# A change to a kernel

A Trainium2 kernel in Tile. Each change is traced through the code before it is run; then its result is given, and at the end why.

## The inputs

From the reference program:

~~~python
D_MODEL = 1024
BATCH = 1
SEQ = 1024
DEPTH = 2
CHUNK = 64
Q_BLOCK = 128
N_EVEN = (DEPTH + 1) // 2
N_ODD = DEPTH // 2
MLA_HEADS = 8
MLA_Q_LORA = 384
MLA_KV_LORA = 256
MLA_NOPE = 64
MLA_ROPE = 32
MLA_V = 64
SB_HEADS = 8
SB_HEAD_DIM = 64
SB_W = SB_HEADS * SB_HEAD_DIM
AB_WIDTH = MLA_HEADS * MLA_V + SB_W
AB_IN = MLA_Q_LORA + MLA_KV_LORA + MLA_ROPE + 3 * SB_W + AB_WIDTH
DIFF_HEADS = 8
DIFF_HEAD_DIM = 64
DIFF_QK = DIFF_HEADS * 2 * DIFF_HEAD_DIM
DIFF_WIDTH = DIFF_HEADS * 2 * DIFF_HEAD_DIM
DIFF_IN = 2 * DIFF_QK + 2 * DIFF_WIDTH
REL_BUCKETS = 32
REL_MAX_DIST = 128
ROPE_THETA = 10000.0
NORM_EPS = 1e-6
SUBLN_EPS = 1e-5
NEG_INF = -1e30
kernel_name = 'hybrid_mla_stickbreak_diffattn_encoder'
_drawn_inputs = setup_inputs
def setup_inputs(seed: int = 0) -> dict:
    key = jax.random.key(seed)
    ks = jax.random.split(key, 24)
    nrm = lambda k, shape, s: jax.random.normal(k, shape, jnp.float32) * s
    D = D_MODEL
    return {
        'x': nrm(ks[0], (BATCH, SEQ, D), 1.0),
        'c': nrm(ks[1], (BATCH, D), 1.0),
        'pos_offset': (jax.random.randint(ks[2], (BATCH,), 0, 64) * CHUNK).astype(jnp.int32),
        'rel_bias_table': nrm(ks[3], (REL_BUCKETS, DIFF_HEADS), 0.5),
        'ada_w': nrm(ks[4], (DEPTH, D, 3 * D), D ** -0.5),
        'ada_b': nrm(ks[5], (DEPTH, 3 * D), 0.01),
        'norm_g': 1.0 + nrm(ks[6], (DEPTH, D), 0.01),
        'final_g': 1.0 + nrm(ks[7], (D,), 0.01),
        'ab_w_in': nrm(ks[8], (N_EVEN, D, AB_IN), D ** -0.5),
        'ab_q_norm_g': 1.0 + nrm(ks[9], (N_EVEN, MLA_Q_LORA), 0.01),
        'ab_kv_norm_g': 1.0 + nrm(ks[10], (N_EVEN, MLA_KV_LORA), 0.01),
        'ab_w_uq': nrm(ks[11], (N_EVEN, MLA_Q_LORA, MLA_HEADS * (MLA_NOPE + MLA_ROPE)), MLA_Q_LORA ** -0.5),
        'ab_w_ukv': nrm(ks[12], (N_EVEN, MLA_KV_LORA, MLA_HEADS * (MLA_NOPE + MLA_V)), MLA_KV_LORA ** -0.5),
        'ab_w_out': nrm(ks[13], (N_EVEN, AB_WIDTH, D), AB_WIDTH ** -0.5),
        'dif_w_in': nrm(ks[14], (N_ODD, D, DIFF_IN), D ** -0.5),
        'dif_lam_q1': nrm(ks[15], (N_ODD, DIFF_HEAD_DIM), 0.1),
        'dif_lam_k1': nrm(ks[16], (N_ODD, DIFF_HEAD_DIM), 0.1),
        'dif_lam_q2': nrm(ks[17], (N_ODD, DIFF_HEAD_DIM), 0.1),
        'dif_lam_k2': nrm(ks[18], (N_ODD, DIFF_HEAD_DIM), 0.1),
        'dif_subln_g': 1.0 + nrm(ks[19], (N_ODD, 2 * DIFF_HEAD_DIM), 0.01),
        'dif_w_out': nrm(ks[20], (N_ODD, DIFF_WIDTH, D), DIFF_WIDTH ** -0.5),
    }
def setup_inputs(seed=0):
    import zlib
    import numpy as np
    out = dict(_drawn_inputs(seed))
    spreads = {}
    factors = {'ada_b': 4.59,
     'norm_g': 8.0,
     'final_g': 34.347,
     'ab_q_norm_g': 8.0,
     'ab_kv_norm_g': 8.0,
     'dif_lam_q1': 4.693,
     'dif_lam_k1': 6.304,
     'dif_lam_q2': 4.985,
     'dif_lam_k2': 8.0,
     'dif_subln_g': 64.0,
     'rel_bias_table': 3.043}
    for name, (base, spread) in spreads.items():
        noise = np.random.default_rng([zlib.crc32(name.encode()), seed]).standard_normal(out[name].shape)
        drawn = base * np.exp(spread * noise) if base else spread * noise
        out[name] = __import__('jax').numpy.asarray(drawn.astype(out[name].dtype))
    for name, factor in factors.items():
        out[name] = (out[name] * factor).astype(out[name].dtype)
    return out
~~~

## The kernel

This version passes the check below. Parts that the changes do not touch are left out, as marked.

~~~python
import math
from contextlib import ExitStack
import numpy as np
import concourse.bass as bass
import concourse.tile as tile
from concourse import mybir
from concourse.masks import make_identity
from concourse._compat import with_exitstack
F32 = mybir.dt.float32
F32R = mybir.dt.float32r
BF16 = mybir.dt.bfloat16
I32 = mybir.dt.int32
AF = mybir.ActivationFunctionType
ALU = mybir.AluOpType
AX = mybir.AxisListType
PSUM = bass.MemoryType.PSUM
DRAM = bass.MemoryType.DRAM
P = 128
D = 1024
S = 1024
KC = D // P
NT = S // P
NB_AB = 22
NEG = -1e30
ORDER = (4, 0, 5, 1, 6, 2, 7, 3)
ORDER_SEQ = (0, 1, 4, 2, 3, 5, 6, 7)
LAM_INIT = 0.8 - 0.6 * math.exp(-0.3)
NREL = 1152
NZB = 4
VB0 = 2
EH = "pool"
EL = "pool"
N_FILL = (3, 3, 2, 3, 2, 3, 4, 4)
QB1 = 3
N_AHEAD = ((0, "vs", 1), (1, "zt", 2), (2, "w_st", 2), (3, "w_st", 2))
SC = "aava"
WLO = ("vec", "vec", "vec", "pool", "pool")
PT1 = 3
MFT = (2, 3)
ZB1 = 2
INV_FREQ = (
# ... lines 42 to 46 left out
BUCKET_STARTS = (
# ... lines 48 to 52 left out
def _two_pi_parts():
    rest = 2.0 * math.pi
    parts = []
    for _ in range(3):
        m, e = math.frexp(rest)
        part = math.ldexp(math.floor(m * 1024.0) / 1024.0, e)
        parts.append(part)
        rest -= part
    parts.append(rest)
    return parts
@with_exitstack
def kernel_body(ctx, tc, a, out):
    nc = tc.nc
    mm = nc.tensor.matmul
    def dma(dst, src):
        dst = dst.bitcast(F32) if dst.dtype == F32R else dst
        src = src.bitcast(F32) if src.dtype == F32R else src
        return nc.sync.dma_start(dst, src)
    const = ctx.enter_context(tc.tile_pool(name="const", bufs=1))
    wpool = ctx.enter_context(tc.tile_pool(name="wpool", bufs=2))
    rpool = ctx.enter_context(tc.tile_pool(name="rpool", bufs=16))
    dram = ctx.enter_context(tc.tile_pool(name="dram", bufs=1, space=DRAM))
    ps_s = ctx.enter_context(tc.tile_pool(name="ps_s", bufs=3, space=PSUM))
    ps_t = ctx.enter_context(tc.tile_pool(name="ps_t", bufs=2, space=PSUM))
    ps_v = ctx.enter_context(tc.tile_pool(name="ps_v", bufs=1, space=PSUM))
    ps_d = ctx.enter_context(tc.tile_pool(name="ps_d", bufs=2, space=PSUM))
    def res(name, dt=F32R):
        return rpool.tile([P, S], dt, name=name, tag="res")
    def s_bank():
        return ps_s.tile([P, 512], F32, name="sc", tag="sc")
    def t_bank():
        return ps_t.tile([P, 512], F32, name="tr", tag="tr")
    def v_bank():
        return ps_v.tile([P, 512], F32, name="pv", tag="pv")
    def d_bank():
        return ps_d.tile([P, 512], F32, name="psd", tag="psd")
    zs_d = dram.tile([4, P, S], F32, name="zs_d")
    yh_d = [dram.tile([8, P, S], F32, name=f"yh{i}_d") for i in range(2)]
    yl_d = [dram.tile([8, P, S], F32, name=f"yl{i}_d") for i in range(2)]
    cqh_d = dram.tile([3, P, S], F32, name="cqh_d")
    cql_d = dram.tile([3, P, S], F32, name="cql_d")
    ckh_d = dram.tile([2, P, S], F32, name="ckh_d")
    ckl_d = dram.tile([2, P, S], F32, name="ckl_d")
    tq_d = dram.tile([2, P, S], F32, name="tq_d")
    rq_d = dram.tile([NT, P], F32, name="rq_d")
    rkv_d = dram.tile([NT, P], F32, name="rkv_d")
    krot_d = dram.tile([P, S], F32, name="krot_d")
    xp_d = dram.tile([S, D], F32, name="xp_d")
    x1_d = dram.tile([S, D], F32, name="x1_d")
    rel_r = dram.tile([8, NREL], F32, name="rel_r")
    rel_d = dram.tile([8, 24, NREL], F32, name="rel_d")
    rin_d = dram.tile([8, NT, P], F32, name="rin_d")
    rst_d = dram.tile([8, NT, P], F32, name="rst_d")
    gate_d = dram.tile([2, D], F32, name="gate_d")
    smalls = const.tile([P, 82], F32, name="smalls")
# ... lines 108 to 110 left out
    identf = const.tile([P, P], F32, name="identf")
    make_identity(nc, identf)
    identb = const.tile([P, P], BF16, name="identb")
    make_identity(nc, identb)
    ones_sq = const.tile([P, P], F32, name="ones_sq")
    nc.gpsimd.memset(ones_sq, 1.0)
    ones = ones_sq[:, 0:1]
    mask_sb = const.tile([P, P], BF16, name="mask_sb")
# ... lines 119 to 121 left out
    mask_ch = const.tile([P, P], BF16, name="mask_ch")
    nc.gpsimd.memset(mask_ch, 0.0)
    nc.gpsimd.memset(mask_ch[0:64, 64:128], NEG)
    modc = [const.tile([P, 16], F32, name=f"modc{i}") for i in range(2)]
    gsc = [const.tile([P, 8], F32, name=f"gsc{i}") for i in range(2)]
    c_act = const.tile([P, 8], F32, name="c_act")
    neglam = const.tile([P, 1], F32, name="neglam")
    subgl = const.tile([P, 1], F32, name="subgl")
    def sub(eng, out_, x_, y_):
        return (nc.vector if eng == "vec" else nc.gpsimd).tensor_tensor(out_, x_, y_, op=ALU.subtract)
    def split(hi, lo, src, eng_hi="act", eng_lo="vec"):
        if eng_hi == "act":
            nc.scalar.copy(hi, src)
        else:
            (nc.vector if eng_hi == "vec" else nc.gpsimd).tensor_copy(hi, src)
        return sub(eng_lo, lo, src, hi.bitcast(F32))
    def wprep(src, n=1024, eng_hi="act", eng_lo="pool", alloc=None):
        st = wpool.tile([P, 1024], F32, name="w_st", tag="w_st")
        dma(st[:, :n], src)
        alloc = alloc or (lambda name: wpool.tile([P, 1024], F32R, name=name, tag=name))
        hi, lo = alloc("w_hi"), alloc("w_lo")
        split(hi[:, :n], lo[:, :n], st[:, :n], eng_hi, eng_lo)
        return hi[:, :n], lo[:, :n]
    def mm3(ps, sh, sl, mh, ml, start, stop):
        mm(ps, sh, mh, start=start, stop=False)
        mm(ps, sh, ml, start=False, stop=False)
        mm(ps, sl, mh, start=False, stop=stop)
    def dense_fm(w, rhs, evac, bank=None):
        wh, wl = (t.rearrange("p (k c) -> p k c", c=P) for t in w)
        nk = len(rhs)
        for half in range(2):
            ps = (bank or d_bank)()
            sl = slice(half * 512, half * 512 + 512)
            for k in range(nk):
                mm3(ps, wh[:, k, :], wl[:, k, :], rhs[k][0][:, sl], rhs[k][1][:, sl], k == 0, k == nk - 1)
            evac(ps, half, sl)
    def rstd_cols(pool, ss, n, scale, eps, name, extra=None, bufs=2):
        h, r, t = (pool.tile([P, n], F32, name=name + x, tag=name + x, bufs=bufs) for x in "hrt")
        if extra is None:
            nc.vector.tensor_scalar(h, ss, scale, eps, op0=ALU.mult, op1=ALU.add)
        else:
            nc.vector.scalar_tensor_tensor(t, extra, eps, extra, op0=ALU.mult, op1=ALU.mult)
            nc.vector.scalar_tensor_tensor(h, ss, scale, t, op0=ALU.mult, op1=ALU.add)
        ri = r.bitcast(I32)
        nc.vector.tensor_scalar(ri, h.bitcast(I32), 1, None, op0=ALU.logical_shift_right)
        nc.vector.tensor_scalar(ri, ri, -1, 0x5F3759DF, op0=ALU.mult, op1=ALU.add)
        nc.vector.tensor_scalar(h, h, -0.5, None, op0=ALU.mult)
        for _ in range(3):
            nc.vector.tensor_mul(t, r, r)
            nc.vector.tensor_mul(t, t, h)
            nc.vector.scalar_tensor_tensor(r, t, 1.5, r, op0=ALU.add, op1=ALU.mult)
        return r
    def row_out(pool, cols, n, dst, bank):
        tr = bank()
        nc.tensor.transpose(tr[0:n, 0:P], cols, identf)
        row = pool.tile([16, P], F32, name="row", tag="row", bufs=2)
        nc.vector.tensor_copy(row[0:n], tr[0:n, 0:P])
        dma(dst, row[0:n])
    def row_bc(src, n):
        o = src.rearrange("(o t) p -> o (t p)", o=1)
        if src.shape[0] == NT:
            return o.to_broadcast([n, S])
        return o.rearrange("o (b x) -> o b x", b=2).to_broadcast([n, 2, 256])
    def cols_bc(dg, cols, bank):
        ps = bank()
        for n in range(4):
            sl = slice(n * P, n * P + P)
            nc.vector.tensor_scalar(dg[:, sl], identf, cols[:, n:n + 1], None, op0=ALU.mult)
            mm(ps[:, sl], ones_sq, dg[:, sl], start=True, stop=True)
        return ps
    def row_sums(tile_of, nt, bank):
        ps = bank()
        for t in range(nt):
            mm(ps[:, t:t + 1], tile_of(t), ones, start=True, stop=True)
        return ps[:, 0:nt]
    def modulate(pool, hT, layer, k, sl, src, eng_hi, eng_lo, tag="hf", bufs=3):
        hf = pool.tile([P, 512], F32, name="hf", tag=tag, bufs=bufs)
        nc.scalar.activation(hf, src, AF.Identity, scale=gsc[layer][:, k:k + 1], bias=modc[layer][:, k:k + 1])
        return split(hT[k][0][:, sl], hT[k][1][:, sl], hf, eng_hi, eng_lo)
    def mod_finish(layer):
        nc.vector.tensor_scalar(gsc[layer], modc[layer][:, 8:16], 1.0, None, op0=ALU.add)
        nc.vector.tensor_mul(gsc[layer], gsc[layer], ng[:, layer * 8:layer * 8 + 8])
    def z_evac(z, func, scale):
        def evac(ps, half, sl):
            nc.scalar.activation(z[:, sl], ps, func, scale=scale)
            if func == AF.Sigmoid:
                nc.vector.tensor_mul(z[:, sl], z[:, sl], ps)
            else:
                nc.vector.scalar_tensor_tensor(z[:, sl], z[:, sl], 1.0, ps, op0=ALU.add, op1=ALU.mult)
        return evac
    def v_evac(vs, scale=None):
        def evac(ps, half, sl):
            if scale is None:
                nc.scalar.copy(vs[:, sl], ps)
            else:
                nc.vector.tensor_mul(vs[:, sl], ps, scale[:, sl])
        return evac
    def v_rows(vs, hi, lo, n):
        for g in range(2):
            tr = t_bank()
            for j in range(4):
                nc.tensor.transpose(tr[:, j * P:(j + 1) * P], vs[:, (4 * g + j) * P:(4 * g + j + 1) * P], identf)
            src = tr.rearrange("p (t e d) -> p t e d", t=4, e=n)
            nc.scalar.copy(hi(g), src)
            sub("vec", lo(g), src, hi(g).bitcast(F32))
    def v_pair(vs, vt):
        v_rows(vs, lambda g: vt[:, 4 * g:4 * g + 4, 0::3, :], lambda g: vt[:, 4 * g:4 * g + 4, 1:3, :], 2)
    def pieces(i):
        L = P * (i + 1)
        if i < 4:
            return [(0, L, max(256, L))]
        return [(0, 512, 512), (512, L - 512, max(256, L - 512))]
    def scores(i, pairs, mask):
        q = slice(i * P, i * P + P)
        got = []
        for lo_, n, nn in pieces(i):
            ps = s_bank()
            diag = mask is not None and lo_ <= i * P < lo_ + n
            for m, (st, mv) in enumerate(pairs):
                mm(ps[:, :nn], st[:, q], mv[:, lo_:lo_ + nn], start=m == 0, stop=not diag and m == len(pairs) - 1)
            if diag:
                mm(ps[:, i * P - lo_:i * P - lo_ + P], identb, mask, start=False, stop=True)
            got.append((ps[:, :n], slice(lo_, lo_ + n)))
        return got
    def transpose_chunk(c, pa, pb):
        tiles = []
        for j in range(c + 1):
# ... lines 249 to 255 left out
            th = pools["pt"].tile([P, 512], F32R, name="pt_h", tag="pt_h")
            tl = pools["pt"].tile([P, 512], F32R, name="pt_l", tag="pt_l")
# ... lines 258 to 262 left out
        return tiles
    def pv_chunk(dst, tiles, passes):
        n = len(tiles)
        for j, tt in enumerate(tiles):
            for m in range(2):
                kb = 2 * j + 1 - m
                ps_ = passes(kb)
                for x, (st, w) in enumerate(ps_):
                    mm(dst, st, tt[w][:, m * 256:m * 256 + 256],
                       start=j == 0 and m == 0 and x == 0,
                       stop=j == n - 1 and m == 1 and x == len(ps_) - 1)
# ... lines 274 to 291 left out
    def w_tile(i):
        if i < 4:
            return pools["pw"].tile([P, 512], F32, name="f0", tag="f0", bufs=2)
        return pools["pw"].tile([P, 1024], F32, name="g0", tag="g0", bufs=3)
    def u_tile(i):
        if i < 4:
            return pools["pu"].tile([P, 514], F32, name="f1", tag="f1", bufs=2)
        return pools["pu"].tile([P, 1026], F32, name="g1", tag="g1", bufs=2)
    def qk_dense(w, hT, b_t, bank=None):
        a_t = pools["qk"].tile([P, S], F32R, name="qk_a", tag="qk_a")
        k_t = pools["qk"].tile([P, S], F32R, name="qk_k", tag="qk_k")
        def evac(ps, half, sl):
            split(a_t[:, sl], k_t[:, sl], ps, "act", "vec")
        dense_fm(w, hT, evac, bank)
        dma(b_t[0:64], k_t[0:64])
        dma(k_t[0:64], a_t[64:128])
        dma(a_t[64:128], a_t[0:64])
        return a_t, b_t, k_t
    def zero_lo(n, pool):
        ts = [pool.tile([P, S], F32R, name=f"qk_b{j}", tag=f"qk_b{j}", bufs=1) for j in range(n)]
        for t_ in ts:
            nc.gpsimd.memset(t_[64:128].bitcast(F32), 0.0)
        return ts
    def half_passes(vt, e):
        st = lambda kb: vt[:, kb, 2 * e:2 * e + 2, :].rearrange("p s d -> p (s d)")
        return lambda kb: [(st(kb), 0), (st(kb), 1)]
    def par_view(ap, par, seq=False):
        if seq:
            return halves(ap[:, 512 * par:512 * par + 512])
        return ap.rearrange("p (b c x) -> p c b x", b=2, c=2)[:, par]
    def halves(ap):
        return ap.rearrange("p (b x) -> p b x", b=2)
    def col(i, seq=False):
        return i if seq else (i // 2) % 2 * 4 + i // 4 * 2 + i % 2
    def put_y(layer, blk, par, y, keep, pool, tag_h, tag_l, bufs):
        if keep is not None:
            split(halves(keep[par][0]), halves(keep[par][1]), y, "act", "vec")
            return
        yh = pool.tile([P, 512], F32R, name="yh", tag=tag_h, bufs=bufs)
        yl = pool.tile([P, 512], F32R, name="yl", tag=tag_l, bufs=bufs)
        split(halves(yh), halves(yl), y, "act", "pool")
        dma(par_view(yh_d[layer][blk], par), halves(yh))
        dma(par_view(yl_d[layer][blk], par), halves(yl))
    def keep_y():
        return [(pools["qk"].tile([P, S], F32R, name="y_h", tag="qk_a")[:, :512],
                 pools["qk"].tile([P, S], F32R, name="y_l", tag="qk_k")[:, :512]) for _ in range(2)]
    def finish_half(pool, pv, par, e, ot, seq=False):
        mine = slice(0, 64) if e == 0 else slice(64, 128)
        other = slice(64, 128) if e == 0 else slice(0, 64)
        cp = pool.tile([P, 512], F32, name="cp", tag="cp", bufs=1)
        nc.scalar.copy(cp[mine], pv[other])
        nc.vector.tensor_tensor(par_view(ot, par, seq)[mine], halves(pv)[mine], halves(cp)[mine], op=ALU.add)
    def load_wo(layer, half, f2s, alloc, gate, eng):
        wo = {}
        for f2 in f2s:
            st = wpool.tile([P, 1024], F32, name="w_st", tag="w_st")
# ... lines 348 to 357 left out
    def load_y(layer, t, f0, n, pool=None):
        yt = []
        for src, nm in ((yh_d[layer], "hi"), (yl_d[layer], "lo")):
            if pool is None:
                y_ = wpool.tile([P, 1024], F32R, name="w_" + nm, tag="w_" + nm)
            else:
                y_ = pool.tile([P, 4 * P], F32R, name="y_" + nm, tag="y_" + nm, bufs=2)
            y_ = y_.rearrange("p (f c) -> p f c", c=P)[:, :n, :]
            dma(y_, src[f0:f0 + n, :, t * P:t * P + P].rearrange("f p c -> p f c"))
            yt.append(y_)
        return {f0 + j: (yt[0][:, j, :], yt[1][:, j, :]) for j in range(n)}
    def rows_of(y2, t, f, seq=False):
        o = col(t, seq) % 4 * P
        return {f: tuple(y_[:, o:o + P] for y_ in y2[col(t, seq) // 4])}
    def cycle_bank():
        cyc[0] += 1
        return (s_bank, s_bank, s_bank, d_bank, d_bank)[cyc[0] % 5]()
    def out_half(ys, wo, fs, x_, xr, bank):
        ps = bank()
        for n, f in enumerate(fs):
            mm3(ps, ys[f][0], ys[f][1], wo[f][0], wo[f][1], n == 0, n == len(fs) - 1)
        nc.vector.tensor_tensor(x_, ps, xr, op=ALU.add)
    def load_gate(pool, layer, half, tag="gate", bufs=1):
        g = pool.tile([P, 512], F32, name="gate", tag=tag, bufs=bufs)
        dma(g, gate_d[layer:layer + 1, half * 512:half * 512 + 512].to_broadcast([P, 512]))
        return g
    pools = {}
    cyc = [0]
    FIN_BANK = (t_bank, s_bank)
    NLD = 6
    hT = [(res(f"h0h{k}"), res(f"h0l{k}")) for k in range(KC)]
    with tc.tile_pool(name="a0", bufs=1, reuse_waits="tile") as a0:
        sgc = a0.tile([P, 8], F32, name="sgc")
        nc.scalar.activation(sgc, c_sb, AF.Sigmoid)
        nc.vector.tensor_mul(c_act, c_sb, sgc)
        cb = a0.tile([P, D], F32, name="cb", tag="cs")
        dma(cb, a["c"].to_broadcast([P, D]))
        csg = a0.tile([P, D], F32, name="csg", tag="junkd")
# ... lines 396 to 398 left out
        def ada_load(k):
            ada_st[k] = a0.tile([P, 2, D], F32, name="ada_st", tag="ld", bufs=NLD)
            return dma(ada_st[k].rearrange("p i d -> p (i d)"), a["ada_t"][k - 1] if k else a["ada_0"])
        def wide(name, tag):
            return a0.tile([P, S], F32, name=name, tag=tag, bufs=4)
        def x_load(g):
            ts = []
            for t in range(4 * g, 4 * g + 4):
                xt = wide("xt", "ab"[g])
                dma(xt, a["x"][t * P:t * P + P, :])
                ts.append(xt)
            return ts
        def x_norm(xts):
            ss = a0.tile([P, 4], F32, name="ss", tag="ss", bufs=2)
            for j, xt in enumerate(xts):
                junk = a0.tile([P, D], F32, name="junk", tag="junk")
                nc.scalar.activation(junk, xt, AF.Square, accum_out=ss[:, j:j + 1])
            rs = rstd_cols(a0, ss, 4, 1.0 / D, 1e-6, "rc")
            for j, xt in enumerate(xts):
                if SC[j] == "a":
                    nc.scalar.activation(xt, xt, AF.Copy, scale=rs[:, j:j + 1])
                else:
                    last = nc.vector.tensor_scalar(xt, xt, rs[:, j:j + 1], None, op0=ALU.mult)
            return last
        def dots(st):
            m = a0.tile([P, 2], F32, name="adm", tag="adm", bufs=4)
            for n in range(2):
                junk = a0.tile([P, D], F32, name="junkd", tag="junkd")
                nc.vector.tensor_tensor_reduce(junk, st[:, n, :], cb, op0=ALU.mult, op1=ALU.add, scale=1.0, scalar=0.0,
                                               accum_out=m[:, n:n + 1])
            return m
        def ada_block(k):
            m = dots(ada_st[k]) if k else a0_ps
            nc.vector.tensor_tensor(modc[0][:, k::8], m, adab[:, k:16:8], op=ALU.add)
            return nc.vector.scalar_tensor_tensor(gsc[0][:, k:k + 1], modc[0][:, 8 + k:9 + k], 1.0, ng[:, k:k + 1],
                                                  op0=ALU.add, op1=ALU.mult)
        def x_mod(g, k, xts, lo):
            tr = t_bank()
            for j in range(4):
                nc.tensor.transpose(tr[:, j * P:(j + 1) * P], xts[j][:, k * P:(k + 1) * P], identf)
            hf = a0.tile([P, 512], F32, name="hf", tag="hf", bufs=3)
            sl = slice(g * 512, g * 512 + 512)
            nc.scalar.activation(hf, tr, AF.Identity, scale=gsc[0][:, k:k + 1], bias=modc[0][:, k:k + 1])
            hi = nc.scalar.copy(hT[k][0][:, sl], hf)
            return sub(lo, hT[k][1][:, sl], hf, hT[k][0][:, sl].bitcast(F32)), hi
        in_a0 = lambda tag, bufs: (lambda t_: (lambda name: t_[:, 0 if name == "w_hi" else 1, :]))(
            a0.tile([P, 2, 1024], F32R, name="wl", tag=tag, bufs=bufs))
        wl = []
        def w_load(b):
            alloc = (lambda name: wpool.tile([P, 1024], F32R, name=name, tag=name)) if b < 2 else \
                in_a0("acc", 1) if b == 2 else in_a0("ld", NLD)
            hi, lo = alloc("w_hi"), alloc("w_lo")
            st = wpool.tile([P, 1024], F32, name="w_st", tag="w_st") if b < 2 else wide("wst", "b")
            dma(st, a["w0"][16 + b])
            split(hi, lo, st, "act", WLO[b])
            wl.append(tuple(t_.rearrange("p (k c) -> p k c", c=P) for t_ in (hi, lo)))
        x0 = x_load(0)
        ada_load(0)
        a0_ps = v_bank()[:, 0:2]
        st0 = ada_st[0].rearrange("p i d -> p (i d)").rearrange("p (k i c) -> p k i c", i=2, c=P)
        for n in range(2):
            for k in range(KC):
                mm(a0_ps[:, n:n + 1], st0[:, k, n, :], c_act[:, k:k + 1], start=k == 0, stop=k == KC - 1)
        normed = x_norm(x0)
        with tc.issue_after(normed.ins):
            known = ada_block(0)
            x_mod(0, 0, x0, "vec")
            with tc.issue_after(known.ins):
                for b in (0, 1):
                    w_load(b)
                ada_load(1)
                for b in (2, 3):
                    w_load(b)
                ada_load(2)
                w_load(4)
        loaded = ada_load(3)
        with tc.issue_after(loaded.ins):
            x1 = x_load(1)
        fb = [s_bank(), s_bank(), s_bank(), d_bank(), d_bank()]
        for k in range(KC):
            if k + 1 < KC:
                known = ada_block(k + 1)
                _, done = x_mod(0, k + 1, x0, "vec")
                if k + 4 < KC:
                    held = ada_load(k + 4)
            if k == 2:
                with tc.issue_after(known.ins), tc.issue_after(done.ins):
                    x_norm(x1)
            for b in range(5):
                mm3(fb[b], wl[b][0][:, k, :], wl[b][1][:, k, :], hT[k][0][:, :512], hT[k][1][:, :512], k == 0, k == KC - 1)
        sqt = {}
        def latent_evac(b, half, ps):
            sl = slice(half * 512, half * 512 + 512)
            if b % 2 == 0:
                sqt[half, b // 2] = wide("lsq", "ab"[half])
            gain, hi_d, lo_d, j = (qg, cqh_d, cql_d, b) if b < 3 else (kvg, ckh_d, ckl_d, b - 3)
            nc.scalar.activation(sqt[half, b // 2][:, b % 2 * 512:b % 2 * 512 + 512], ps, AF.Square)
            lh = a0.tile([P, 512], F32R, name="lat_h", tag="lat_h", bufs=2)
            ll = a0.tile([P, 512], F32R, name="lat_l", tag="lat_l", bufs=2)
            nc.scalar.activation(lh, ps, AF.Copy, scale=gain[:, j:j + 1])
            nc.vector.scalar_tensor_tensor(ll, ps, gain[:, j:j + 1], lh.bitcast(F32), op0=ALU.mult, op1=ALU.subtract)
            dma(hi_d[j][:, sl], lh)
            return dma(lo_d[j][:, sl], ll)
        for k in range(KC):
            ready, _ = x_mod(1, k, x1, "vec")
        for b in range(5):
            latent_evac(b, 0, fb[b])
        for b in range(5):
            ps = (s_bank, d_bank)[b % 2]()
            for k in range(KC):
                mm3(ps, wl[b][0][:, k, :], wl[b][1][:, k, :], hT[k][0][:, 512:], hT[k][1][:, 512:], k == 0, k == KC - 1)
            latent_evac(b, 1, ps)
        with tc.issue_after(ready.ins):
            pos_i = a0.tile([P, 1], I32, name="pos_i")
            dma(pos_i, a["pos"].to_broadcast([P, 1]))
            pos_f = a0.tile([P, 1], F32, name="pos_f")
            nc.vector.tensor_copy(pos_f, pos_i)
            ar = a0.tile([P, S], F32, name="ar", tag="ld", bufs=NLD)
            dma(ar, a["arange"].to_broadcast([P, S]))
            cs = a0.tile([P, S], F32, name="cs", tag="cs")
            nred = a0.tile([P, S], F32, name="nred", tag="junkd")
            nc.vector.tensor_scalar(ar, ar, pos_f, cst[:, 0:1], op0=ALU.add, op1=ALU.mult)
            nc.vector.tensor_scalar(nred, ar, 1.0 / (2.0 * math.pi), cst[:, 1:2], op0=ALU.mult, op1=ALU.add)
            nc.vector.tensor_scalar(nred, nred, 12582912.0, None, op0=ALU.add)
            nc.vector.tensor_scalar(nred, nred, -12582912.0, None, op0=ALU.add)
            for part in _two_pi_parts():
                nc.vector.scalar_tensor_tensor(ar, nred, -part, ar, op0=ALU.mult, op1=ALU.add)
            nc.vector.tensor_scalar(ar, ar, cst[:, 2:3], 3.1415925, op0=ALU.add, op1=ALU.min)
            nc.vector.tensor_scalar(ar, ar, -3.1415925, None, op0=ALU.max)
            nc.scalar.activation(cs, ar, AF.Sin, scale=cst[:, 3:4])
            lamt = a0.tile([P, 4, 64], F32, name="lamt", tag="ld", bufs=NLD)
            dma(lamt.rearrange("p n d -> p (n d)"), a["lam"].to_broadcast([P, 256]))
            lj = a0.tile([P, 2, 64], F32, name="lj")
            nc.vector.tensor_mul(lj, lamt[:, 0::2, :], lamt[:, 1::2, :])
            le = a0.tile([P, 2], F32, name="le")
            nc.vector.reduce_sum(le, lj, axis=AX.X)
            nc.scalar.activation(le, le, AF.Exp)
            nc.vector.tensor_tensor(neglam, le[:, 1:2], le[:, 0:1], op=ALU.subtract)
            nc.vector.tensor_scalar(neglam, neglam, -LAM_INIT, None, op0=ALU.add)
            nc.vector.tensor_scalar(subgl, subg, 0.5 * (1.0 - LAM_INIT), None, op0=ALU.mult)
        tab = a0.tile([32, 8], F32, name="tab")
        dma(tab, a["tab"])
        rows = a0.tile([8, NREL], F32, name="rows", tag="junk")
        for s3 in range(3):
            cl = slice(s3 * 384, s3 * 384 + 384)
            oh = a0.tile([32, 512], F32, name="oh", tag="hf", bufs=3)
            dma(oh[:, :384], a["onehot"][:, cl])
            ps = t_bank()
            mm(ps[0:8, :384], tab, oh[:, :384], start=True, stop=True)
            nc.scalar.mul(rows[:, cl], ps[0:8, :384], 8.0)
        dma(rel_r, rows)
        gt = a0.tile([P, 16], F32, name="gt")
        def ada_rest():
            bias = adab.rearrange("p (i n) -> p i n", n=8)
            for n in range(2):
                dst, b_ = ((gt, bias[:, 2::3, :]), (modc[1], bias[:, 3:5, :]))[n]
                dst = dst.rearrange("p (i n) -> p i n", n=8)
                for k in range(KC):
                    st = a0.tile([P, 2, D], F32, name="ada_st", tag="ld", bufs=NLD)
                    dma(st.rearrange("p i d -> p (i d)"), a["ada_r"][n, k])
                    nc.vector.tensor_tensor(dst[:, :, k], dots(st), b_[:, :, k], op=ALU.add)
                    yield k
        rest = ada_rest()
        def more(n):
            with tc.issue_after(ready.ins):
                for _ in range(n):
                    next(rest, None)
        def latent_norm(b0, n, row_d):
            part = lambda half, b: sqt[half, b // 2][:, b % 2 * 512:b % 2 * 512 + 512]
            for half in range(2):
                for b in range(b0 + 1, b0 + n):
                    nc.gpsimd.tensor_tensor(part(half, b0), part(half, b0), part(half, b), op=ALU.add)
            ss = row_sums(lambda t: part(t // 4, b0)[:, t % 4 * P:t % 4 * P + P], NT, v_bank)
            r = rstd_cols(a0, ss, NT, 1.0 / (n * P), 1e-6, "rl")
            row_out(a0, r, NT, row_d, v_bank)
        krt = wide("krt", "b")
        def kr_evac(ps, half, sl):
            nc.vector.tensor_mul(krt[:, sl], ps, cs[:, sl])
        latent_norm(0, 3, rq_d)
        latent_norm(3, 2, rkv_d)
        rqb = wide("rqb", "b")
        dma(rqb, row_bc(rq_d, P))
        more(3)
        te = wide("te", "a")
        nc.vector.tensor_copy(te[0:64], rqb[0:64])
        nc.vector.tensor_mul(te[64:128], rqb[64:128], cs[64:128])
        dma(tq_d[0], te)
        to = wide("to", "a")
        nc.vector.tensor_mul(to[0:64], rqb[0:64], cs[0:64])
        nc.vector.tensor_copy(to[64:128], rqb[64:128])
        dma(tq_d[1], to)
        with tc.issue_after(held.ins):
            wkr = wprep(a["w0"][21])
        dense_fm(wkr, hT, kr_evac, s_bank)
        more(2)
        krc = wide("krc", "b")
        for qd in range(4):
            o = qd ^ 1
            nc.scalar.copy(krc[32 * qd:32 * qd + 32], krt[32 * o:32 * o + 32])
        nc.gpsimd.tensor_tensor(krt, krt, krc, op=ALU.add)
        dma(krot_d, krt)
        more(2)
        for h in range(8):
            dma(rel_d[h], rel_r[h:h + 1, :].to_broadcast([24, NREL]))
        for b in range(NZB):
            z = wide("zb", "a")
            with tc.issue_after(held.ins):
                wz = wprep(a["w0"][8 + 4 + b])
            dense_fm(wz, hT, z_evac(z, AF.Sigmoid, 1.0), s_bank)
            dma(zs_d[b], z)
            more(4)
        more(16)
        row_out(a0, gt, 16, gate_d.rearrange("i (n p) -> (i n) p", p=P), t_bank)
        mod_finish(1)
    at0 = ExitStack()
    enter = lambda st, name, bufs, side="left": st.enter_context(
        tc.tile_pool(name=name, bufs=bufs, side=side, reuse_waits="tile"))
    pools["qk"] = enter(at0, "qk0", 2, "right")
    qkp = pools["qk"]
    atb = ExitStack()
    pools["pw"] = enter(atb, "pw0", 2)
    pools["pt"] = enter(atb, "pt0", 3)
    yp = enter(atb, "yp0", 2)
    mp = enter(atb, "mp", 1)
    sbp = ExitStack()
    pools["pu"] = enter(sbp, "pu0", 2)
    zp = enter(sbp, "zp0", 2)
    def v_tiles():
        vs = yp.tile([P, S], F32, name="vs", tag="vs", bufs=1)
        vt = yp.tile([P, NT, 4, 64], F32R, name="vt", tag="vt", bufs=VB0)
        return vs, vt
    qb = zero_lo(2, zp)
    for pr in range(4):
        ot = yp.tile([P, S], F32, name="ot", tag="ot", bufs=1)
        vs, vt = v_tiles()
        qk = [qk_dense(wprep(a["w0"][2 * pr]), hT, qb[0])]
        dense_fm(wprep(a["wv0"][pr]), hT, v_evac(vs))
        v_pair(vs, vt)
        zt = zp.tile([P, S], F32, name="zt", tag="zt")
        for e in range(2):
            a_t, b_t, k_t = qk[e]
            def sb_weights(i):
                L = P * (i + 1)
                u, w = u_tile(i), w_tile(i)
                nc.gpsimd.memset(u[:, L:L + 1], 1.0)
                for ps, sl in scores(i, [(a_t, k_t), (b_t, k_t)], mask_sb):
                    nc.scalar.activation(u[:, sl], ps, AF.Sigmoid, scale=-0.125)
                    nc.scalar.activation(w[:, sl], ps, AF.Sigmoid, scale=0.125)
                ur = u[:, 0:L][:, ::-1]
                nc.vector.tensor_tensor_scan(ur, ur, ur, 1.0, op0=ALU.mult, op1=ALU.bypass)
                nc.vector.tensor_mul(w[:, :L], w[:, :L], u[:, 1:L + 1])
                return w
            run_heads(sb_weights, half_passes(vt, e), lambda pv, par: finish_half(yp, pv, par, e, ot))
            if e == 0:
                qk.append(qk_dense(wprep(a["w0"][2 * pr + 1]), hT, qb[1]))
                dense_fm(wprep(a["w0"][8 + pr]), hT, z_evac(zt, AF.Sigmoid, 1.0))
        if pr < 4 - NZB:
            zm = zp.tile([P, S], F32, name="zt", tag="zt")
            dense_fm(wprep(a["w0"][12 + NZB + pr]), hT, z_evac(zm, AF.Sigmoid, 1.0))
            dma(zs_d[NZB + pr], zm)
        nc.gpsimd.tensor_mul(ot, ot, zt)
        for par in range(2):
            put_y(0, 4 + pr, par, par_view(ot, par), None, yp, "yh", "yl", 1)
    sbp.close()
    mla = ExitStack()
    wop = enter(at0, "wop", 4, "right")
    mf = enter(mla, "mf", 1)
    mscale = 96.0 ** -0.5
    ck, cq = [], []
    for b in range(2):
        ck.append((res(f"ckh{b}"), res(f"ckl{b}")))
        dma(ck[b][0], ckh_d[b])
        dma(ck[b][1], ckl_d[b])
    rkv = mp.tile([P, S], F32, name="rkv", tag="rkv")
    dma(rkv, row_bc(rkv_d, P))
    for b in range(3):
        cq.append((res(f"cqh{b}"), res(f"cql{b}")))
        dma(cq[b][0], cqh_d[b])
        dma(cq[b][1], cql_d[b])
    tq = [res(f"tqt{e}", F32) for e in range(2)]
    for e in range(2):
        dma(tq[e], tq_d[e])
    kst = [(res(f"ksh{e}"), res(f"ksl{e}")) for e in range(2)]
    rr = (slice(64, 128), slice(0, 64))
    nr = (slice(0, 64), slice(64, 128))
    for half in range(2):
        sl = slice(half * 512, half * 512 + 512)
        kr_t = mp.tile([P, 512], F32, name="kr_t", tag="mq_f", bufs=2)
        dma(kr_t, krot_d[:, sl])
        for e in range(2):
            split(kst[e][0][rr[e], sl], kst[e][1][rr[e], sl], kr_t[rr[e]], "act", "pool")
    wo_alloc = lambda n: wop.tile([P, S], F32R, name=n, tag="wo")
    def rows_part(half, wo, fs, src):
        sl = slice(half * 512, half * 512 + 512)
        for t in range(NT):
            ys = load_y(0, t, fs[0], len(fs), mf)
            xr = mf.tile([P, 512], F32, name="xr", tag="xr", bufs=2)
            dma(xr, src[t * P:t * P + P, sl])
            out_half(ys, wo, fs, xr, xr, d_bank)
            dma(xp_d[t * P:t * P + P, sl], xr)
            yield
    def fill():
        for half in range(2):
            yield from rows_part(half, load_wo(0, half, (2, 3), wo_alloc, load_gate(mf, 0, half, "xr", 2), nc.gpsimd), (4, 5, 6, 7), a["x"])
        yield from rows_part(0, wo_a, (0, 1, 2), xp_d)
    filler = fill()
    y_last = None
    def mla_prep(h):
        pr, e = divmod(h, 2)
        qh_ = qkp.tile([P, S], F32R, name="mq_h", tag="qk_a")
        ql_ = qkp.tile([P, S], F32R, name="mq_l", tag="qk_k")
        def q_evac(ps, half, sl):
            qt = mp.tile([P, 512], F32, name="mq_f", tag="mq_f", bufs=2)
            nc.vector.tensor_mul(qt, ps, tq[e][:, sl])
            split(qh_[:, sl], ql_[:, sl], qt, "act", "pool")
        def kn_evac(ps, half, sl):
            knp = mp.tile([P, 512], F32, name="kn_f", tag="mq_f", bufs=2)
            nc.vector.tensor_mul(knp, ps, rkv[:, sl])
            for e_ in range(2):
                split(kst[e_][0][nr[e_], sl], kst[e_][1][nr[e_], sl], knp[nr[e_]], "act", "pool")
        if e == 0:
            pair["wq"] = wprep(a["wuq"][pr], 768, EH, EL)
        dense_fm([w[:, e * 384:e * 384 + 384] for w in pair["wq"]], cq, q_evac)
        if e == 0:
            pair["ot"] = yp.tile([P, S], F32, name="ot", tag="ot", bufs=1)
            vs, pair["vt"] = v_tiles()
            wkv = wprep(a["wukv"][pr], 512, EH, EL)
            dense_fm([w[:, 0:256] for w in wkv], ck, v_evac(vs, rkv))
            dense_fm([w[:, 256:512] for w in wkv], ck, kn_evac)
            v_pair(vs, pair["vt"])
            pair["zt"] = mf.tile([P, S], F32, name="zt", tag="zt", bufs=1)
# ... lines 730 to 733 left out
    for h in range(8):
# ... lines 735 to 743 left out
        lst = mp.tile([P, NT], F32, name="lst", tag="lst", bufs=2)
        lst2 = mp.tile([P, 4], F32, name="lst2", tag="lst2", bufs=2)
        def mla_weights(i):
            w = w_tile(i)
            st = mp.tile([P, 3], F32, name="st", tag="st", bufs=4)
# ... lines 749 to 761 left out
        def mla_mid(par):
            c1 = slice(4 * par, 4 * par + 4)
            rl = mp.tile([P, 4], F32, name="rl", tag="rl", bufs=2)
            if not seq:
                nc.vector.tensor_tensor(lst[:, 4 * par + 2:4 * par + 4], lst[:, 4 * par + 2:4 * par + 4],
                                        lst2[:, 2 * par:2 * par + 2], op=ALU.add)
            elif par == 1:
                nc.vector.tensor_tensor(lst[:, 4:8], lst[:, 4:8], lst2, op=ALU.add)
            nc.vector.reciprocal(rl, lst[:, c1])
            row_out(mp, rl, 4, rin_d[h, c1], t_bank)
            rb = mp.tile([P, 512], F32, name="rb", tag="rb", bufs=1)
# ... lines 773 to 775 left out
        def mla_done(pv, par):
            finish_half(yp, pv, par, e, ot, seq)
            if e == 1:
                z_, o_ = par_view(zt, par, seq), par_view(ot, par, seq)
                nc.vector.tensor_tensor(o_, o_, z_, op=ALU.mult)
                put_y(0, pr, par, o_, y_last, yp, "yh", "yl", 1)
# ... lines 782 to 784 left out
        for _ in range(N_FILL[h]):
            next(filler)
    next(filler, None)
    wo_b = load_wo(0, 1, (0, 1), wo_alloc, load_gate(mf, 0, 1, "xr", 2), nc.gpsimd)
    hT = [(res(f"h1h{k}"), res(f"h1l{k}")) for k in range(KC)]
    xs = {}
    ssq = [mp.tile([P, 4], F32, name=f"ss{g}") for g in range(2)]
    def e_load(t):
        ys = load_y(0, t, 0, 3, mf if t % 4 in MFT else None)
        ys.update(rows_of(y_last, t, 3, True))
        return ys
    def e_left(t, bank):
        sl = slice(0, 512)
        out_half(rows_of(y_last, t, 3, True), wo_a, (3,), xs[t][:, sl], xs[t][:, sl], bank)
    def e_right(t, ys, bank):
        sl = slice(512, 1024)
        out_half(ys, wo_b, (0, 1, 2, 3), xs[t][:, sl], xs[t][:, sl], bank)
    def e_square(t, junk):
        dma(x1_d[t * P:t * P + P, :], xs[t])
        nc.scalar.activation(junk, xs[t], AF.Square, accum_out=ssq[t // 4][:, t % 4:t % 4 + 1])
    def e_norm(pool, ts):
        g, j = divmod(ts[0], 4)
        n = len(ts)
        rs = rstd_cols(pool, ssq[g][:, j:j + n], n, 1.0 / D, 1e-6, f"rd{n}", bufs=1)
        for t in ts:
            r = rs[:, t - ts[0]:t - ts[0] + 1]
            if t % 2:
                nc.scalar.activation(xs[t], xs[t], AF.Copy, scale=r)
            else:
                nc.vector.tensor_scalar(xs[t], xs[t], r, None, op0=ALU.mult)
    def e_mod(g, ks, bank, *hf):
        for k in ks:
            tr = bank()
            for j in range(4):
                nc.tensor.transpose(tr[:, j * P:(j + 1) * P], xs[4 * g + j][:, k * P:(k + 1) * P], identf)
            modulate(hf[0], hT, 1, k, slice(g * 512, g * 512 + 512), tr, "vec", "pool" if k % 2 else "vec", *hf[1:])
    xs[0] = yp.tile([P, D], F32, name="x1_0", tag="vs", bufs=1)
    xv = yp.tile([P, 2, D], F32, name="x1_v", tag="vt", bufs=VB0)
    xs[1], xs[2] = xv[:, 0, :], xv[:, 1, :]
    xs[3] = mp.tile([P, D], F32, name="x1_3", tag="rkv")
    junk = wpool.tile([P, 1024], F32, name="junk", tag="w_st")
# ... lines 826 to 834 left out
    with tc.tile_pool(name="c0", bufs=1, reuse_waits="tile") as c0:
        junk = c0.tile([P, D], F32, name="junk")
        e_norm(c0, range(4))
        for t in range(4, 8):
            xs[t] = c0.tile([P, D], F32, name=f"x1_{t}")
            dma(xs[t], xp_d[t * P:t * P + P, :])
            e_right(t, ys[t], s_bank)
        for t in range(4, 8):
            e_left(t, s_bank)
            e_square(t, junk)
        e_mod(0, range(KC), d_bank, c0)
# ... lines 846 to 859 left out
    for h in range(8):
        bank = s_bank if h == 0 else d_bank
        comps = []
        for c in range(2):
            comps.append(qk_dense(wprep(a["w1"][2 * h + c]), hT, qb[nq % QB1], bank))
            nq += 1
            if c == 0:
                vs = yp.tile([P, S], F32, name="vs", tag="vs")
                dense_fm(wprep(a["wv1"][h]), hT, v_evac(vs), bank)
                zt = yp.tile([P, S], F32, name="zt", tag="zt", bufs=ZB1)
                dense_fm(wprep(a["w1"][16 + h]), hT, z_evac(zt, AF.Tanh, 0.5), bank)
        v_t = yp.tile([P, NT, 2, 128], F32R, name="v_t", tag="v_t")
        v_rows(vs, lambda g: v_t[:, 4 * g:4 * g + 4, 0:1, :], lambda g: v_t[:, 4 * g:4 * g + 4, 1:2, :], 1)
        tz = yp.tile([P, S], F32, name="tz", tag="tz")
        rel = rel_d[h]
        dma(tz, bass.AP(tensor=rel.tensor, offset=rel.offset + 127, ap=[[NREL - 16, 8], [NREL - 1, 16], [1, S]]))
        nc.gpsimd.memset(tz[0:64, 960:1024], NEG)
        lst = yp.tile([P, NT], F32, name="lst", tag="lst", bufs=2)
        lst2 = yp.tile([P, 4], F32, name="lst2", tag="lst2", bufs=2)
        fin = []
        seq = h == 7
        def diff_weights(i):
            L = P * (i + 1)
            c1 = col(i, seq)
            st = yp.tile([P, 10], F32, name="st", tag="st", bufs=4)
            es = (u_tile(i), w_tile(i))
            for c in range(2):
# ... lines 887 to 889 left out
                for n, (ps, sl) in enumerate(got):
                    nc.vector.tensor_tensor_reduce(e_[:, sl], ps, tz[:, S - L + sl.start:S - L + sl.stop], op0=ALU.add,
                                                   op1=ALU.max, scale=1.0, scalar=-3e38, accum_out=st[:, n:n + 1])
                if i < 4:
# ... lines 894 to 899 left out
            nc.vector.scalar_tensor_tensor(st[:, 6:7], st[:, 5:6], neglam, lst[:, c1:c1 + 1], op0=ALU.mult,
                                           op1=ALU.mult)
            nc.vector.scalar_tensor_tensor(es[1][:, :L], es[1][:, :L], st[:, 6:7], es[0][:, :L], op0=ALU.mult, op1=ALU.add)
            return es[1]
        rb = yp.tile([P, S], F32, name="rb", tag="rb")
# ... lines 905 to 922 left out
        def diff_done(pv, par):
            ov = yp.tile([P, 512], F32, name="ov", tag="ov", bufs=2)
            nc.scalar.copy(ov, pv)
            sq = yp.tile([P, 512], F32, name="sq", tag="sq", bufs=2)
# ... lines 927 to 940 left out
    for pair_ in (N_AHEAD[0:2], N_AHEAD[2:4]):
        ys = {}
        for t, tag, bufs in pair_:
            ys[t] = load_y(1, t, 0, 6)
            ahead[t] = (wpool if tag == "w_st" else yp).tile([P, D], F32, name="xa", tag=tag, bufs=bufs)
# ... lines 946 to 951 left out
    with tc.tile_pool(name="e0", bufs=1, reuse_waits="tile") as e0:
        fg = e0.tile([P, D], F32, name="fg")
        dma(fg, a["final_g"].to_broadcast([P, D]))
        for t in range(NT):
            if t in ahead:
                xr, f0 = ahead[t], 6
            else:
                f0 = 0
                xr = e0.tile([P, D], F32, name="xr", tag="xr", bufs=4)
# ... lines 961 to 963 left out
            xn = e0.tile([P, D], F32, name="xn", tag="xn", bufs=3)
            ss = e0.tile([P, 2], F32, name="ss", tag="ss", bufs=2)
            junk = e0.tile([P, D], F32, name="junk", tag="junk", bufs=1)
# ... lines 967 to 970 left out
            s1 = e0.tile([P, 1], F32, name="s1", tag="s1", bufs=2)
            nc.vector.tensor_tensor(s1, ss[:, 0:1], ss[:, 1:2], op=ALU.add)
            r = rstd_cols(e0, s1, 1, 1.0 / D, 1e-6, "rg")
            for half in range(2):
# ... lines 975 to 978 left out
def _layout(inputs):
    f = {k: np.asarray(v) for k, v in inputs.items()}
    def blk(w):
        k = w.shape[0] // P
        return w.reshape(k, P, w.shape[1]).transpose(1, 0, 2).reshape(P, -1)
    def wo_blk(w):
        return w.reshape(4, 2, P, 2, 512).transpose(3, 0, 2, 1, 4).reshape(2, 4, P, 1024)
    def cols(v):
        return v.reshape(-1, P).T
    def rows(w):
        return w.transpose(2, 3, 1, 0).reshape(8, P, 2 * D)
# ... lines 990 to 995 left out
    blocks += [np.concatenate([kr, sw(kr), kr, sw(kr)], axis=1)]
    w0 = np.stack([blk(b) for b in blocks])
    wv0 = np.stack([blk(vs[:, b * P:b * P + P]) for b in range(4)])
    uq = f["ab_w_uq"][0].reshape(384, 8, 96)
# ... lines 1000 to 1018 left out
    for (s, b), (e, _) in zip(starts[:-1], starts[1:]):
        onehot[b, s + 1023:e + 1023] = 1.0
    cst = np.zeros((P, 4), np.float32)
    for p in range(P):
        is_cos = (p // 32) % 2 == 0
        cst[p] = (INV_FREQ[p % 16], 0.25 if is_cos else 0.0, math.pi / 2 if is_cos else 0.0,
                  1.0 if is_cos or p % 32 >= 16 else -1.0)
    arrays = {
        "x": f["x"][0], "pos": f["pos_offset"].reshape(1, 1), "tab": f["rel_bias_table"],
        "c": f["c"].reshape(1, D),
        "ada_0": blk(f["ada_w"][0, :, :2 * D].reshape(D, 2, 8, P)[:, :, 0].reshape(D, 2 * P)),
        "ada_t": rows(f["ada_w"][0, :, :2 * D].reshape(D, 2, 8, P))[1:],
        "ada_r": np.stack([rows(f["ada_w"][:, :, 2 * D:].transpose(1, 0, 2).reshape(D, 2, 8, P)),
                           rows(f["ada_w"][1, :, :2 * D].reshape(D, 2, 8, P))]),
        "ada_b": f["ada_b"], "final_g": f["final_g"].reshape(1, D),
        "smalls": np.concatenate([cols(f["c"][0]), cst, cols(f["ada_b"][0]), cols(f["ada_b"][1]), cols(f["norm_g"][0]),
                                  cols(f["norm_g"][1]), cols(f["ab_q_norm_g"][0]), cols(f["ab_kv_norm_g"][0]),
                                  cols(f["dif_subln_g"][0])], axis=1),
        "w0": w0, "wv0": wv0, "wuq": wuq, "wukv": wukv, "wo0": wo_blk(f["ab_w_out"][0]),
        "w1": np.stack(b1), "wv1": np.stack([blk(v[:, P * i:P * i + P]) for i in range(8)]),
        "wo1": wo_blk(f["dif_w_out"][0]),
# ... lines 1040 to 1043 left out
def kernel(**inputs):
# ... lines 1045 to 1049 left out
    for name, arr in arrays.items():
        aps[name] = nc.dram_tensor(f"in_{name}_dram", arr.shape, mybir.dt.from_np(arr.dtype), kind="ExternalInput").ap()
    out = nc.dram_tensor("out_0_dram", (S, D), F32, kind="ExternalOutput").ap()
    with tile.TileContext(nc, schedule_with_timeline_sim=True) as tc:
        kernel_body(tc, aps, out)
    r = run_bass_kernel_spmd(nc, [{f"in_{n}_dram": arr for n, arr in arrays.items()}], core_ids=[0])
    return np.asarray(r.results[0]["out_0_dram"]).reshape(1, S, D)
~~~

## The check

Each version is built for the chip and then run in the instruction-level simulator with its race detector on. The run must end, and the outputs must be finite and agree with the reference within bounds. A version can fail by a data race, a semaphore race, a deadlock, NaN or inf, wrong values, a read of memory that it has not written, or a refusal by the build. The simulator fills memory that was never written with NaN and refuses most reads of bytes that still belong to an earlier tile. Tile gives a tile its slot at its first write; tiles of one tag take their slots in the order in which the code first writes them, while other ready work may be reordered; a deadlock over slots is found when the kernel is built.

## Change 1, to the kernel above

~~~diff
--- before.py
+++ after.py
@@ -560,7 +560,7 @@
                     yield k
         rest = ada_rest()
         def more(n):
-            with tc.issue_after(ready.ins):
+            with tc.issue_after(turned.ins):
                 for _ in range(n):
                     next(rest, None)
         def latent_norm(b0, n, row_d):
@@ -574,11 +574,13 @@
         krt = wide("krt", "b")
         def kr_evac(ps, half, sl):
             nc.vector.tensor_mul(krt[:, sl], ps, cs[:, sl])
+        with tc.issue_after(held.ins):
+            wkr = wprep(a["w0"][21])
+        dense_fm(wkr, hT, kr_evac, s_bank)
         latent_norm(0, 3, rq_d)
         latent_norm(3, 2, rkv_d)
         rqb = wide("rqb", "b")
         dma(rqb, row_bc(rq_d, P))
-        more(3)
         te = wide("te", "a")
         nc.vector.tensor_copy(te[0:64], rqb[0:64])
         nc.vector.tensor_mul(te[64:128], rqb[64:128], cs[64:128])
@@ -587,17 +589,13 @@
         nc.vector.tensor_mul(to[0:64], rqb[0:64], cs[0:64])
         nc.vector.tensor_copy(to[64:128], rqb[64:128])
         dma(tq_d[1], to)
-        with tc.issue_after(held.ins):
-            wkr = wprep(a["w0"][21])
-        dense_fm(wkr, hT, kr_evac, s_bank)
-        more(2)
         krc = wide("krc", "b")
         for qd in range(4):
             o = qd ^ 1
             nc.scalar.copy(krc[32 * qd:32 * qd + 32], krt[32 * o:32 * o + 32])
         nc.gpsimd.tensor_tensor(krt, krt, krc, op=ALU.add)
-        dma(krot_d, krt)
-        more(2)
+        turned = dma(krot_d, krt)
+        more(4)
         for h in range(8):
             dma(rel_d[h], rel_r[h:h + 1, :].to_broadcast([24, NREL]))
         for b in range(NZB):
~~~

### Trace

1. The hunks, in order.
- `more(n)`: `tc.issue_after(ready.ins)` becomes `tc.issue_after(turned.ins)`. It touches the generator that loads `ada_st` (tag "ld", 6 slots) and runs `dots` on VectorE.
- `wkr = wprep(a["w0"][21])` and `dense_fm(wkr, hT, kr_evac, s_bank)` move ahead of both `latent_norm` calls. Tags w_st, w_hi, w_lo (2 slots each), PSUM tag sc (3), and `krt` (tag "b", 4) are touched.
- `more(3)` after `rqb` goes.
- The old `wkr` place and `more(2)` go.
- `turned = dma(krot_d, krt)` is named, and `more(2)` becomes `more(4)`.

2. Is `turned` bound before the closure reads it? `more` is a nested function in `kernel_body`, and `turned` is assigned in the same scope, inside a `with`, which opens no scope. The first call is `more(4)`, the line after `turned = dma(krot_d, krt)`. The helper `dma` returns `nc.sync.dma_start(...)`, and `.ins` is already used on such a result in `loaded = ada_load(3)` and `held = ada_load(k + 4)`. The name and type hold.

3. Does the generator still run to its end? It yields 2 × 8 = 16 times. Formerly 3 + 2 + 2 + 4·4 + 16 = 39 calls were offered; now 4 + 16 + 16 = 36. After `more(4)` n=0, k=0..3 are traced; z block b=0 takes k=4..7; b=1 takes n=1, k=0..3; b=2 takes the last four. `next(rest, None)` absorbs the surplus. `gt` and `modc[1]` are completely written before `row_out(a0, gt, 16, ...)` and `mod_finish(1)`.

4. What does the new edge order? It is a NoSync edge from each instruction traced on the issuing engine of `turned`, which is SP. Thus the `ada_st` DMAs of `more` come after the `krot_d` store on the SP queue; `dots` on VectorE gets none. Formerly `ready` was a VectorE `sub`, so the edge held the VectorE dots back. Now dots are free, yet each waits for its own DMA, which is behind `turned`. The semaphores for data remain Tile's.

5. Can the SP order close a cycle? `turned` needs `krt` after the GpSimd add, which needs `krc` (ScalarE copies), `krt` evacuated from s_bank, and `cs`. `cs` needs `ar`, tag "ld", `pos_f`, and DMAs traced before. None of these needs an `ada_rest` tile. Tag "ld" first writes: ada_st 0..7, w_load 3 and 4 interleaved, then `ar`, `lamt`, then `ada_rest`. `ar` and `lamt` are traced before `more`, so their slots precede it. No wait leads from `turned` back to `more`.

6. Does the moved `wkr` order behind `held` still work? `held` is last bound at k=3 (k+4=7): `ada_load(7)`, an SP DMA, so the w_st load is after it. `ada_load(7)` needs a "ld" slot, freed by earlier `ada_block`s and, for w_load 3 and 4, by all latent matmuls. Allocations in "ld": ada 0 needs none; sequence ada0, ada1, wl3, ada2, wl4, ada3, ada4, ada5, ada6, ada7: ten over six slots. ada4 takes the sixth or a freed slot (ada0, 1, 2, 3 free in turn); ada5..7 take slots of ada0..2. These are unchanged and all written before wkr.

7. Do w_hi and w_lo slots work? `w_load(0)` and `w_load(1)` hold both slots of each until the half-1 latent matmuls for b=0 and b=1. `wkr` w_hi is the third tile; it waits for b=0's half-1 matmuls, traced before. The next are `wz`, traced after. The relative order among wpool tiles is unchanged: wkr, then wz.

8. Does the earlier move change "b" slots? Tag "b" has four slots. Order of tile() calls: x1 four tiles share "b" (x_load(1) gives "ab"[1]), `wst` for b=2,3,4 in "b", `sqt` half 1 in "b" (three tiles), then krt, rqb, krc. First writes formerly: lsq ×3, rqb, krt, krc, because krt's first write came in the dense after rqb. Now: lsq ×3, krt, rqb, krc.
 Follow the slots. After x1 releases, lsq half 1 occupies three and one is free for krt. rqb then needs an lsq slot, or a fifth. The lsq tiles of half 1 are released by `row_sums` in `latent_norm`: the first covers b=0..2 (sqt[1,0] and half of sqt[1,1]); the second covers b=3,4 (second half of sqt[1,1], and sqt[1,2]).

9. Can rqb get a slot? sqt[1,0] holds b=0,1, and is last used in latent_norm(0,3). It frees after the `row_sums` of the query part. rqb's DMA needs `rq_d`, which follows that same row_sums, so slot 4-of-4 is free by then. krc takes sqt[1,1] or sqt[1,2], free after latent_norm(3,2), which depends on neither krt nor krc. No cycle. Formerly rqb took the free slot and krt an lsq slot; both work.

10. Tag "a": the four tiles of `x_load(0)`, lsq half 0 ×3, te, to, then z blocks. The order is untouched.

11. PSUM. `krt` dense takes two s_bank tiles after the latent half-1 banks (b=0,2,4 in sc). fb's three sc tiles release at `latent_evac(b, 0)`; the half-1 ones release at their evacuations. kr_evac needs `cs`, on VectorE after the trig chain, with no PSUM need. `latent_norm` uses v_bank (one slot): a0_ps released, then ss, transpose, in the same order as before. s_bank is not used by latent_norm, so the moved matmuls on PE wait only for earlier matters.

12. Engine order. The moved `kr_evac` on VectorE waits for PE, PE for `wkr`; rstd_cols is traced behind it. Does wkr's preparation need anything of rstd? It needs SP, ScalarE copy and GpSimd subtract. GpSimd's lsq adds come after; none is a prerequisite of wkr. The chain closes.

13. DRAM: `krot_d` is read in the MLA part by `dma(kr_t, krot_d[:, sl])`, after the store; `tq_d` and `rq_d` keep writer before reader. te reads rqb and cs only, not krt. Values are the same arithmetic.

14. Weighing. No fault was found. The riskiest new access is krt's first write ahead of rqb in tag "b"; `ss = row_sums(...)`, which releases sqt[1,0] before `rq_d` exists, closes it. The edge on `turned` closes since `ar` and `lamt` precede it. A pass is forecast, with a residue of scheduler risk over slots.

Verdict before the run: it passes the check (chance of passing: 84 in 100).

### Result

The version deadlocked.

~~~text
DeadlockException: Deadlock detected!
Tile cs_815 (needed by I-827, InstActivation from kernel.py::528) is waiting for a slot of tag 'cs' (without tag= or offset=, a tile's tag is its name) of pool 'a0' (bufs=1); all of that tag's slots are held by cb_149.
Tile ckh0_4541 (needed by I-4543, InstDMACopy from kernel.py::70) is waiting for a slot of tag 'res' of pool 'rpool' (bufs=16); all of that tag's slots are held by h0h0_127, h0h1_129, h0h2_131, h0h3_133, h0h4_135, h0h5_137, h0h6_139, h0h7_141, h0l0_128, h0l1_130, h0l2_132, h0l3_134, h0l4_136, h0l5_138, h0l6_140, h0l7_142.
Tile w_hi_1231 (needed by I-1233, InstTensorCopy from kernel.py::134) is waiting for a slot of tag 'w_hi' (without tag= or offset=, a tile's tag is its name) of pool 'wpool' (bufs=2); all of that tag's slots are held by w_hi_1043, w_hi_1137.
Tile w_st_1420 (needed by I-1421, InstDMACopy from kernel.py::70) is waiting for a slot of tag 'w_st' (without tag= or offset=, a tile's tag is its name) of pool 'wpool' (bufs=2); all of that tag's slots are held by w_st_1229, w_st_1323.
Tile sc_1074 (needed by I-1075, InstMatmult from kernel.py::146) is waiting for a slot of tag 'sc' (without tag= or offset=, a tile's tag is its name) of pool 'ps_s' (bufs=3); all of that tag's slots are held by sc_1047, sc_865, sc_891.
If the tiles on a line above must be live at the same time, raise bufs= for their tag or give some of them another tag.
  line 1051, in kernel: with tile.TileContext(nc, schedule_with_timeline_sim=True) as tc:
~~~

## Trying a fix

`cs_815` cannot take the one slot of tag "cs", held by `cb_149`. `cb` is read by every `dots` call, so its last readers are the sixteen of `ada_rest`. The Sin that first writes `cs` waits for them. `issue_after(turned.ins)` puts their `ada_st` loads behind the `krot_d` store, which needs `krt`, and `kr_evac` reads `cs`: a cycle that step 5 missed. `sc_865` and `sc_891` fit the two banks that `kr_evac` cannot empty; the other lines are waits further back. The edge set it off: `ready` needed no `cs`. A repair that keeps the edge can free `cs` from `cb`. A new tag would cost 4 KiB per partition with roughly 205 KiB in use; tag "acc" holds only `wl[2]`, of 8 KiB, dead after the latent matmuls. No other printed tile is caught so.

~~~diff
--- before.py
+++ after.py
@@ -516,5 +516,5 @@
             ar = a0.tile([P, S], F32, name="ar", tag="ld", bufs=NLD)
             dma(ar, a["arange"].to_broadcast([P, S]))
-            cs = a0.tile([P, S], F32, name="cs", tag="cs")
+            cs = a0.tile([P, S], F32, name="cs", tag="acc")
             nred = a0.tile([P, S], F32, name="nred", tag="junkd")
             nc.vector.tensor_scalar(ar, ar, pos_f, cst[:, 0:1], op0=ALU.add, op1=ALU.mult)
~~~

`cs` now waits for the half-1 matmuls of b=2, which need neither `turned` nor an `ada_rest` tile. `cb` keeps its slot until the last `dots`, and nothing asks for that slot afterwards. The 4 KiB tile fits in the 8 KiB slot, so the space total stays. The edge on `turned` and the earlier `wkr` remain. The risk is another cycle that this one hid, in tag "b" or "ld", or a use of "acc" in left-out lines; both look unlikely. Chance of passing: 86 in 100.

The patched version passed the check.

The run bears out that freeing `cs` from `cb`'s slot removes the deadlock; it was not run on a chip. The patch cures the fault and gives up no part of the change: the edge on `turned` and the early `wkr` stay. That "acc" holds only `wl[2]` rested on left-out lines too. The run does not test the figure of 205 KiB, nor whether a separate tag would have fitted.

## Why change 1 failed

The deciding rule is Tile's, borne out by the message and the run: a slot passes on only after its holder's last use, and here those uses are traced later than the tile that wants the slot. Before the change the edge was on `ready`, a VectorE subtract. It left the SP loads free, so the dots could finish and release `cb`.

On a chip. The build stops while the instructions are being ordered, so no program exists and nothing reaches a chip.

The trace in hindsight. Step 5 went wrong. It listed `cs` among the needs of `turned` and closed with "None of these needs an `ada_rest` tile". It checked the slots of `ar` and `lamt` in "ld" but never the slot of `cs` itself. The printed lines `cb = a0.tile([P, D], F32, name="cb", tag="cs")` and `cs = a0.tile([P, S], F32, name="cs", tag="cs")`, in a pool with bufs=1, show the sharing. Step 4 had already put the loads behind `turned`. Step 12 says "The chain closes" after following only PE and `wkr`, and leaves out that `kr_evac` also waits for `cs`. Step 14 inherits the mistake.

Step 6 miscounts: ada0, ada1, the b=3 weights, ada2, the b=4 weights and ada3 fill the six "ld" slots, so ada4 is the seventh and needs a freed one; "ada 0 needs none" holds only if it means a freed slot, since ada0 takes the first of the six. Step 8 reverses an order: the three `wst` tiles of tag "b" are traced before `x_load(1)`. It also lets `row_sums` release all three half-1 lsq tiles, but the last reader of `sqt[1, 2]` is the GpSimd add in `latent_norm(3, 2, rkv_d)`. None of these slips decides the case.

To carry over. When an ordering edge moves a group of instructions behind a later one, list every tile the group reads or writes, find which tiles wait for those slots by tag, and check that the edge's target does not depend on any of them.
